# A change to a kernel

A Trainium2 kernel in Tile. Each change is traced through the code before it is run; then its result is given, and at the end why.

## The inputs

From the reference program:

~~~python
D_MODEL = 1024
BATCH = 1
SEQ = 256
DEPTH = 1
MEM_LEN = 256
CHUNK = 64
ML_HEADS = 4
ML_DV = D_MODEL // ML_HEADS
ML_DQK = ML_DV // 2
ML_QK_W = ML_HEADS * ML_DQK
ML_V_W = ML_HEADS * ML_DV
GDN_DK = 128
GDN_DV = 128
GDN_QK_HEADS = D_MODEL // GDN_DK
GDN_V_HEADS = 2 * GDN_QK_HEADS
GDN_QK_W = GDN_QK_HEADS * GDN_DK
GDN_V_W = GDN_V_HEADS * GDN_DV
GDN_CONV_CH = 2 * GDN_QK_W + GDN_V_W
CONV_K = 4
XA_HEADS = 4
XA_DH = D_MODEL // XA_HEADS
N_EXPERTS = 32
TOP_K = 4
D_EXPERT = D_MODEL
SWIGLU_LIMIT = 7.0
SWIGLU_ALPHA = 1.702
MOE_BLOCK = 256
DN_ALPHA = (2 * DEPTH) ** 0.25
DN_BETA = (8 * DEPTH) ** -0.25
LN_EPS = 1e-5
RMS_EPS = 1e-6
IN_SPLITS = (ML_QK_W, ML_QK_W, ML_V_W, ML_V_W, 2 * ML_HEADS,
             GDN_CONV_CH, GDN_V_W, GDN_V_HEADS, GDN_V_HEADS, D_MODEL, D_MODEL)
IN_W = sum(IN_SPLITS)
kernel_name = 'hybrid_mlstm_gdn_xattn_moe_deepnorm'
~~~

The reference program's inputs, by name, type and shape:

~~~text
x: float32 [1, 256, 1024]
mem: float32 [1, 256, 1024]
ln_in_g: float32 [1024]
ln_in_b: float32 [1024]
w_in: float32 [1, 1024, 11304]
ml_gate_bias: float32 [1, 8]
ml_norm_g: float32 [1, 1024]
gdn_conv_w: float32 [1, 4, 4096]
gdn_a_log: float32 [1, 16]
gdn_dt_bias: float32 [1, 16]
gdn_norm_g: float32 [1, 128]
w_branch_ml: float32 [1, 1024, 1024]
w_branch_gdn: float32 [1, 2048, 1024]
w_mix_out: float32 [1, 1024, 1024]
ln1_g: float32 [1, 1024]
ln1_b: float32 [1, 1024]
xa_wq: float32 [1, 1024, 1024]
xa_wk: float32 [1, 1024, 1024]
xa_wv: float32 [1, 1024, 1024]
xa_wo: float32 [1, 1024, 1024]
ln2_g: float32 [1, 1024]
ln2_b: float32 [1, 1024]
w_router: float32 [1, 1024, 32]
b_router: float32 [1, 32]
w_gu: float32 [1, 32, 1024, 2048]
b_gu: float32 [1, 32, 2048]
w_dn: float32 [1, 32, 1024, 1024]
b_dn: float32 [1, 32, 1024]
ln3_g: float32 [1, 1024]
ln3_b: float32 [1, 1024]
~~~

## The kernel

This version passes the check below. Parts that the changes do not touch are left out, as marked.

~~~python
from contextlib import ExitStack
import concourse.bass as bass
import concourse.tile as tile
from concourse import mybir
from concourse._compat import with_exitstack
F32 = mybir.dt.float32
F32R = mybir.dt.float32r
BF16 = mybir.dt.bfloat16
I32 = mybir.dt.int32
U32 = mybir.dt.uint32
AF = mybir.ActivationFunctionType
OP = mybir.AluOpType
AX = mybir.AxisListType
PSUM = bass.MemoryType.PSUM
DRAM = bass.MemoryType.DRAM
S = 256
D = 1024
KT = 8
CH = 64
NCH = S // CH
HQ = 8
HV = 16
MH = 4
NE = 32
CAP = 64
ALPHA = 2.0 ** 0.25
NEG = -1.0e30
SPIN = (6, 5)
RING = 23
ORD = "qqqkqkkkvvvvvvvvmmmmmmmm"
JY = 2
FILL = ["", "", "g", "", "u", ""]
IY = 4
R1 = 9
GB = 2
GR = 0
GK = 1
KD = (1, 0, 1, 0, 1, 1, 0, 1)
KS = 10
DS = 6
LN1Y = 2
GM_PRE = 3
R0 = 2
LY = 3
LY0 = 2
LY1 = 1
RY = [1, 0, 1, 2, 1, 2]
LK = 2
# ... lines 49 to 51 left out
    def __init__(self, w2d, r0, c0, x, tm=False, first=True, last=True, evac=None, before=None, after=None):
        self.w2d, self.r0, self.c0, self.x, self.tm = w2d, r0, c0, x, tm
        self.first, self.last, self.evac, self.before, self.after = first, last, evac, before, after
        self.ps, self.half_evac = None, None
@with_exitstack
def tile_layer(ctx: ExitStack, tc: tile.TileContext, A, out, stop=None):
# ... lines 58 to 62 left out
    const = ctx.enter_context(tc.tile_pool(name="const", bufs=1))
    keep = ctx.enter_context(tc.tile_pool(name="keep", bufs=1))
    dram = ctx.enter_context(tc.tile_pool(name="dram", bufs=1, space=DRAM))
    pctx = ctx.enter_context(ExitStack())
    psum = pctx.enter_context(tc.tile_pool(name="psum", bufs=1, space=PSUM))
    sm = ctx.enter_context(tc.tile_pool(name="small", bufs=2))
    rctx = ctx.enter_context(ExitStack())
    wpool = rctx.enter_context(tc.tile_pool(name="wpool", bufs=1, side="right"))
    act1 = rctx.enter_context(tc.tile_pool(name="act1", bufs=6, side="right"))
    tctx = ctx.enter_context(ExitStack())
    TMP = [tctx.enter_context(tc.tile_pool(name="tmp", bufs=9, side="right"))]
    lctx = ctx.enter_context(ExitStack())
    act2 = lctx.enter_context(tc.tile_pool(name="act2", bufs=9))
    mk_pool = lctx.enter_context(tc.tile_pool(name="mix_small", bufs=1))
    def ps_proj(name):
        return psum.tile([128, 512], F32, name=name, tag="pp", bufs=3)
    def ps_misc(name):
        return psum.tile([128, 512], F32, name=name, tag="pt", bufs=5)
    def a1(shape, dt, name):
        return act1.tile(shape, dt, name=name, tag="a1")
    def a2(shape, dt, name):
        return act2.tile(shape, dt, name=name, tag="a2")
    def t2(shape, name, dt=F32):
        return TMP[-1].tile(shape, dt, name=name, tag="t2")
    def bcast_row(dst, ap1d):
        nc.gpsimd.dma_start(dst, bass.AP(tensor=ap1d.tensor, offset=ap1d.offset, ap=[[0, 128], [1, D]]))
    def dump(t):
        nc.sync.dma_start(out[0].rearrange("(t p) d -> p t d", p=128), t)
    blocks = []
    sides = []
    def load(b, by_cols=False):
        b.raw = wpool.tile([128, KT, 256], F32, name="w_raw", tag="w_raw", bufs=2)
        b.hi, b.lo = [], []
        for c in range(2 if by_cols else 0):
            cs = slice(c * 128, (c + 1) * 128)
            nc.sync.dma_start(b.raw[:, :, cs],
                              b.w2d[b.r0:b.r0 + D, b.c0 + c * 128:b.c0 + (c + 1) * 128].rearrange("(k p) c -> p k c", p=128))
        for kh in range(0 if by_cols else 2):
            r0 = b.r0 + kh * 512
            nc.sync.dma_start(b.raw[:, 4 * kh:4 * kh + 4],
                              b.w2d[r0:r0 + 512, b.c0:b.c0 + 256].rearrange("(k p) c -> p k c", p=128))
    def split_part(b, c):
        if b.tm:
            shape, raw = [128, 4, 256], b.raw[:, 4 * c:4 * c + 4]
        else:
            shape, raw = [128, KT, 128], b.raw[:, :, c * 128:(c + 1) * 128]
        sp = wpool.tile([128, 2] + shape[1:], F32R, name="w_sp", tag="w_sp", bufs=4)
        hi, lo = sp[:, 0], sp[:, 1]
        nc.scalar.copy(hi, raw)
        nc.vector.tensor_sub(lo, raw, hi)
        b.hi.append(hi)
        b.lo.append(lo)
# ... lines 115 to 135 left out
    def step_sides():
        for g in list(sides):
            try:
                next(g)
            except StopIteration:
                sides.remove(g)
    def drain(g):
        if g in sides:
            for _ in g:
                pass
            sides.remove(g)
    def spawn(g):
        sides.append(g)
        try:
            next(g)
        except StopIteration:
            sides.remove(g)
        return g
    def run_blocks(seq, ahead=()):
        full = list(seq) + list(ahead)
        def get(i):
            return full[i] if i < len(full) else None
# ... lines 158 to 184 left out
    def evac_now(gen):
        for _ in gen:
            pass
    ident = const.tile([128, 128], F32, name="ident")
    imj = mk_pool.tile([128, 128], F32, name="imj")
    nc.gpsimd.iota(imj, pattern=[[1, 128]], base=0, channel_multiplier=-1, allow_small_or_imprecise_dtypes=True)
    nc.vector.tensor_scalar(ident, imj, 0.0, None, op0=OP.is_equal)
    ones = const.tile([128, 128], F32, name="ones")
    nc.vector.memset(ones, 1.0)
    eps_ln = const.tile([128, 1], F32, name="eps_ln")
    nc.vector.memset(eps_ln, 1e-5)
    tri = const.tile([128, 128], BF16, name="tri")
    nc.gpsimd.tensor_scalar(tri, imj, 0.0, None, op0=OP.is_gt)
    ones_b = const.tile([128, 128], BF16, name="ones_b")
    nc.gpsimd.memset(ones_b, 1.0)
    eps_rms = const.tile([128, 1], F32, name="eps_rms")
# ... lines 201 to 204 left out
    hres = keep.tile([128, 2, D], F32, name="hres")
    def affine_col(dst, src, g, b, on_act):
        if on_act:
            nc.scalar.activation(dst, src, AF.Identity, bias=b, scale=g)
        else:
            nc.vector.tensor_scalar(dst, src, g, b, op0=OP.mult, op1=OP.add)
# ... lines 211 to 226 left out
    def gen_affine(gb, g, b, n):
        bcast_row(gb[:, 0], g)
        bcast_row(gb[:, 1], b)
        for _ in range(n):
            yield
        for t in range(2):
            yield
            nc.vector.tensor_mul(hres[:, t], hres[:, t], gb[:, 0])
            yield
            nc.vector.tensor_add(hres[:, t], hres[:, t], gb[:, 1])
    def small_params():
        P = {}
# ... lines 239 to 241 left out
        rb = P["rb"] = mk_pool.tile([128, 2], F32, name="rb")
        nc.gpsimd.memset(rb, 0.0)
        def col(dst, ap, off, n, step):
            nc.gpsimd.dma_start(dst, bass.AP(tensor=ap.tensor, offset=ap.offset + off, ap=[[step, n], [1, 1]]))
# ... lines 246 to 250 left out
        P["smif"] = mk_pool.tile([128, KT, 8], F32, name="smif")
        P["sgab"] = mk_pool.tile([128, KT, 32], F32, name="sgab")
# ... lines 253 to 260 left out
    P = small_params()
# ... lines 262 to 265 left out
    mask128 = mk_pool.tile([128, 128], F32, name="mask128")
    nc.vector.tensor_scalar(mask128, imj, 0.0, NEG, op0=OP.is_lt, op1=OP.mult)
    mask_t = mk_pool.tile([128, CH], F32, name="mask_t")
    mask_n = mk_pool.tile([128, CH], F32, name="mask_n")
# ... lines 270 to 273 left out
    sel_m = mk_pool.tile([32 + MH, MH, 128], F32R, name="sel_m")
    sel_t = a2([48, HQ * 128 + S], F32R, "sel_p")
    sel_p = sel_t[:, :HQ * 128].rearrange("r (h a j) -> r h a j", h=HQ, a=2)
    r16 = mk_pool.tile([16, 2, HQ], F32, name="r16")
    nc.vector.tensor_copy(r16, ident[:16, :16].rearrange("r (p h) -> r p h", p=2))
    rst = mk_pool.tile([96, 2, 3, HQ], F32, name="rst")
# ... lines 280 to 282 left out
    sgn = mk_pool.tile([128, 1], F32, name="sgn")
# ... lines 284 to 296 left out
    kT_d = dram.tile([128, KT * S], F32, name="kT_d")
    memT_d = dram.tile([2, 128, KT * S], F32R, name="memT_d")
    C = {}
    def gen_ln_in():
        st = sm.tile([128, 2, 2, 6], F32, name="ln_st0")
        mv = sm.tile([128, 2, 4], F32, name="ln_mv0")
# ... lines 303 to 316 left out
        gbc = mk_pool.tile([128, 16], F32, name="gbc_in")
# ... lines 318 to 323 left out
    def ev_xk(u):
        def f(ps):
            nc.scalar.copy(kT_sp[:, 2 * u:2 * u + 2], ps)
            if u == 3:
                for i, m in enumerate((memT_hi, memT_lo)):
                    nc.gpsimd.dma_start(memT_d[i], m.rearrange("p k t -> p (k t)"))
                nc.gpsimd.dma_start(kT_d, kT_sp.rearrange("p k t -> p (k t)"))
            return
            yield
        return f
    def gen_rows0():
        fac = C["fac"] = mk_pool.tile([128, 1], F32, name="fac")
# ... lines 336 to 348 left out
        cw = C["cw"] = mk_pool.tile([128, 4, 32], F32, name="cw")
        nc.vector.tensor_copy(cw, pv[:, 0:128].rearrange("p (j t) -> p j t", j=4))
        ng = C["ng"] = mk_pool.tile([128, 9], F32, name="ng")
# ... lines 352 to 354 left out
    def gen_rows():
        rb, fac = P["rb"], C["fac"]
        ps = ps_misc("ps_small")
# ... lines 358 to 361 left out
        stack = C["stack"] = mk_pool.tile([96, S], F32, name="stack")
        nc.vector.memset(stack, 0.0)
        L = slice(64, 112)
        R = a2([128, 8, S], F32, "row_tmp")
# ... lines 366 to 406 left out
        gcol = C["gcol"] = mk_pool.tile([128, NCH, 3, HQ], F32, name="gcol")
        nc.vector.tensor_copy(gcol, pg)
        edec = C["edec"] = mk_pool.tile([128, NCH, HQ], F32, name="edec")
        nc.vector.tensor_sub(edec, gcol[:, :, 2], gcol[:, :, 0])
        nc.scalar.activation(edec, edec, AF.Exp)
        egam = C["egam"] = mk_pool.tile([128, NCH, HQ], F32, name="egam")
# ... lines 413 to 420 left out
        mcs = C["mcs"] = mk_pool.tile([32 + MH, S], F32R, name="mcs")
# ... lines 422 to 437 left out
        egt = C["egt"] = mk_pool.tile([128, NCH, HV], F32, name="egt")
        nc.scalar.activation(egt, pe1, AF.Exp)
        mflo = C["mflo"] = mk_pool.tile([128, 2, MH], F32, name="mflo")
        nc.scalar.activation(mflo, pc[:, :, 1], AF.Exp, scale=-1.0)
        mcol = C["mcol"] = mk_pool.tile([128, 2, MH], F32, name="mcol")
# ... lines 443 to 466 left out
    kq, vP, kdt = [], [], []
    ss = mk_pool.tile([128, NCH, 16], F32, name="ss")
    one_col = mk_pool.tile([128, 63], F32, name="one_col")
    nc.gpsimd.memset(one_col, 0.0)
    nc.gpsimd.memset(one_col[:, 31:32], 1.0)
    ss_sel = mk_pool.tile([64, 8, 2], F32, name="ss_sel")
# ... lines 473 to 476 left out
    b2 = mk_pool.tile([128, NCH, HQ], F32, name="b2")
    begam = mk_pool.tile([128, NCH, HQ], F32, name="begam")
    rbeta = mk_pool.tile([128, NCH, HQ], F32, name="rbeta")
    def conv_taps(ps, ch0):
        cw = C["cw"]
        y = t2([128, 2, S], "cv_y")
        for c in range(2):
            nc.scalar.activation(y[:, c], ps[:, c], AF.Copy, scale=cw[:, 3, ch0 + c:ch0 + c + 1])
        for j in range(1, 4):
            for c in range(2):
                nc.vector.scalar_tensor_tensor(y[:, c, j:], ps[:, c, :S - j], cw[:, 3 - j, ch0 + c:ch0 + c + 1],
                                               y[:, c, j:], op0=OP.mult, op1=OP.add)
        return y
# ... lines 490 to 537 left out
    def gen_kk():
        e_t, e_n, gcol = C["e_t"], C["e_n"], C["gcol"]
        yield
        t = sm.tile([128, NCH, HQ], F32, name="b2_t")
# ... lines 542 to 559 left out
    def gen_inv():
        a_n = C["e_n"]
        an2 = a_n.rearrange("p h c j -> p (h c) j")
        a_d = dram.tile([4, 32, 32, 32], F32, name="a_d")
# ... lines 564 to 586 left out
        xt_d = dram.tile([4, 32, 32, 32], F32, name="xt_d")
        x_d = dram.tile([2, 32, 32, 32], F32, name="x_d")
# ... lines 589 to 640 left out
    oss = mk_pool.tile([128, NCH, HQ], F32, name="oss")
    def gen_scan():
# ... lines 643 to 646 left out
        for c in range(NCH):
            V = {}
            def key_state(g):
                gs = slice(4 * g, 4 * g + 4)
                p = ps_misc("ps_ks").rearrange("p (h d) -> p h d", h=4)
                for k in range(4):
                    for par in range(2):
                        nc.tensor.matmul(p[par * 64:par * 64 + 64, k], kq[g][:, k, c, 0], st[:, 4 * g + k, par],
                                         start=True, stop=True)
                t1 = t2([128, 4, 128], "sc_t")
                nc.vector.tensor_mul(t1, p, begam[:, c, gs][:, :, None].to_broadcast([128, 4, 128]))
                nc.vector.tensor_sub(vP[g][:, :, c], vP[g][:, :, c], t1)
            def solve(g):
# ... lines 660 to 665 left out
                V[g] = t2([128, 4, 128], "vn")
                nc.scalar.copy(V[g], p)
                if c:
                    p = ps_misc("ps_qs").rearrange("p (h d) -> p h d", h=4)
                    for k in range(4):
                        for par in range(2):
                            nc.tensor.matmul(p[par * 64:par * 64 + 64, k], kq[g][:, k, c, 1], st[:, 4 * g + k, par],
                                             start=True, stop=True)
                    nc.vector.tensor_mul(vP[g][:, :, c], p, egam[:, c, gs][:, :, None].to_broadcast([128, 4, 128]))
# ... lines 675 to 719 left out
        t = sm.tile([128, NCH, HQ], F32, name="os_t")
# ... lines 721 to 735 left out
    M = {}
    def ev_mqk(u):
        def f(ps):
            if "qk" not in M:
                M["qk"] = a1([128, 2, MH, S], F32, "mqk")
            nc.scalar.activation(M["qk"][:, u // 2, 2 * (u % 2):2 * (u % 2) + 2], ps, AF.Copy,
                                 scale=1.0 if u < 2 else 128.0 ** -0.5)
            return
            yield
        return f
    def ev_mv(u):
        def f(ps):
            if "v" not in M:
                M["v"] = a1([128, 2, MH, 256], F32, "mvt")
            nc.scalar.copy(M["v"][:, :, u], ps)
            return
            yield
        return f
    def gen_mlstm():
        mqk, mvt, mc, mcol, mflo = M["qk"], M["v"], C["mcs"], C["mcol"], C["mflo"]
        hm = M["h"] = a1([128, 2, D], F32, "hm")
        v4 = mk_pool.tile([128, 3, MH, 2], F32, name="ml_v")
        E = {}
# ... lines 759 to 805 left out
    def ev_gm(u):
        def f(ps):
            if "gm" not in M:
                M["gm"] = a1([128, KT, S], F32, "gm")
            nc.scalar.activation(M["gm"][:, 2 * u:2 * u + 2], ps, AF.Sigmoid)
            return
            yield
        return f
    def ev_mo(u):
        def f(ps):
            drain(M["gen"])
            if "hT" not in M:
                M["hT"] = (a1([128, KT, S], F32R, "hmT_hi"), a1([128, KT, S], F32R, "hmT_lo"))
            hi, lo = M["hT"]
# ... lines 820 to 831 left out
            ks = slice(2 * u, 2 * u + 2)
            nc.scalar.copy(hi[:, ks], sg)
            nc.vector.tensor_sub(lo[:, ks], sg, hi[:, ks])
        return f
    def ev_yml(u):
        def f(ps):
            m = M["gm"][:, 2 * u:2 * u + 2]
            nc.vector.tensor_mul(m, m, ps)
            return
            yield
        return f
    og = []
    def ev_gz(u):
        def f(ps):
            drain(C["scan"])
            if len(og) <= u // 4:
                og.append((a2([128, KT, S], F32R, f"og_hi{u // 4}"), a2([128, KT, S], F32R, f"og_lo{u // 4}")))
            sg = t2([128, 2, S], "gate_s")
            nc.scalar.activation(sg, ps, AF.Silu)
            hi, lo = og[u // 4]
            ks = slice(2 * (u % 4), 2 * (u % 4) + 2)
            nc.vector.tensor_mul(sg, sg, C["oT"][u // 4][:, ks])
            yield
            nc.scalar.copy(hi[:, ks], sg)
            nc.vector.tensor_sub(lo[:, ks], sg, hi[:, ks])
        return f
    mT = []
    def ev_gg(u):
        def f(ps):
            if "gg" not in M:
                M["gg"] = a1([128, 4, 2, S], F32, "gg")
            nc.scalar.activation(M["gg"][:, u], ps, AF.Sigmoid)
            return
            yield
        return f
    def ev_yg(u):
        def f(ps):
            if not mT:
                mT.extend([a1([128, KT, S], F32R, "mT_hi"), a1([128, KT, S], F32R, "mT_lo")])
            sg = M["gg"][:, u]
            ks = slice(2 * u, 2 * u + 2)
            for c in range(2):
                nc.vector.tensor_mul(sg[:, c], sg[:, c], ps[c])
            nc.vector.tensor_add(sg, sg, M["gm"][:, ks])
            nc.scalar.copy(mT[0][:, ks], sg)
            nc.vector.tensor_sub(mT[1][:, ks], sg, mT[0][:, ks])
            return
            yield
        return f
    LN = {}
    def ev_res(which, u):
        def f(ps, t=slice(0, 2)):
            if which not in LN:
                LN[which] = (sm.tile([128, 2, 4, 6], F32, name=f"ln_st{which}"), sm.tile([128, 2, 4], F32, name=f"ln_mv{which}"))
            cs = slice(u * 256, (u + 1) * 256)
            nc.vector.scalar_tensor_tensor(hres[:, t, cs], hres[:, t, cs], ALPHA, ps, op0=OP.mult, op1=OP.add)
            for i in (range(2) if isinstance(t, slice) else [t]):
                nc.vector.bn_stats(LN[which][0][:, i, u], hres[:, i, cs])
            return
            yield
        return f
    def ev_norm(which):
        def f(ps, t):
            for _ in ev_res(which, 3)(ps, t):
                pass
            st, mv = LN[which]
            nc.vector.bn_aggr(mv[:, t, 0:2], st[:, t])
            nc.scalar.activation(mv[:, t, 2:3], mv[:, t, 1:2], AF.Sqrt, bias=eps_ln)
            nc.vector.reciprocal(mv[:, t, 3:4], mv[:, t, 2:3])
            nc.vector.tensor_scalar(hres[:, t], hres[:, t], mv[:, t, 0:1], mv[:, t, 3:4], op0=OP.subtract, op1=OP.mult)
        return f
# ... lines 903 to 911 left out
    for b in ORD:
        conv.append({"q": q_b, "k": k_b, "v": v_b, "m": side_m}[b].pop(0))
    gm_b = [Block(w_in, 0, GM0 + u * 256, xh, evac=ev_gm(u)) for u in range(4)]
    ph2 = gm_b[:GM_PRE] + [Block(w_in, 0, MO0 + u * 256, xh, evac=ev_mo(u)) for u in range(4)] + gm_b[GM_PRE:]
# ... lines 916 to 919 left out
    for u in range(4):
        br.append(Block(wbg, 0, u * 256, None, last=False))
        br.append(Block(wbg, 1024, u * 256, None, first=False, evac=ev_yg(u)))
    mix = [Block(A["w_mix_out"][0], 0, u * 256, None, tm=True, evac=ev_res(1, u) if u < 3 else None) for u in range(4)]
    mix[3].half_evac = ev_norm(1)
# ... lines 925 to 929 left out
    def spin(n):
        for _ in range(n):
            nc.tensor.matmul(idle[:, :128], ident, ident, start=True, stop=True)
# ... lines 933 to 938 left out
    for i, ps in enumerate(trs):
        ks = slice(2 * i, 2 * i + 2)
        nc.scalar.copy(memT_hi[:, ks], ps)
        nc.vector.tensor_sub(memT_lo[:, ks], ps, memT_hi[:, ks])
        if i == 1:
# ... lines 944 to 949 left out
    def start_kk():
        def g():
            yield from gen_kk()
            yield from gen_inv()
            while C.get("v_done", 0) < HQ:
                yield
            yield from gen_scan()
        C["scan"] = spawn(g())
    conv[KS].before = start_kk
    def start_decay():
        spawn(gen_decay())
    conv[DS].before = start_decay
    run_blocks(conv, ph2[:2])
    for g in list(sides):
        if g is not C["scan"]:
            drain(g)
    M["gen"] = spawn(gen_mlstm())
    run_blocks(ph2, yml[:2])
    for g in list(sides):
        if g is not C["scan"]:
            drain(g)
    for b in yml:
# ... lines 972 to 975 left out
    run_blocks(gz, br[:2])
    for g in list(sides):
        drain(g)
    for u in range(4):
        br[2 * u].x = og[0]
        br[2 * u + 1].x = og[1]
    run_blocks(br, mix[:2])
    for g in list(sides):
        drain(g)
    for b in mix:
        b.x = mT
    XA = {}
    def load_mem2():
        for i in range(2):
            XA["m"] = XA.get("m", ()) + (a1([128, KT, S], F32R, f"memT2_{i}"),)
            nc.gpsimd.dma_start(XA["m"][i].rearrange("p k t -> p (k t)"), memT_d[i])
# ... lines 992 to 995 left out
    run_blocks(mix, xv_b[:2])
    for g in list(sides):
        drain(g)
    for b in xv_b:
# ... lines 1000 to 1002 left out
    TMP.append(rctx.enter_context(tc.tile_pool(name="tmp2", bufs=6, side="right", reuse_waits="tile")))
    late = ctx.enter_context(tc.tile_pool(name="late", bufs=1, reuse_waits="tile"))
    ring1 = ctx.enter_context(tc.tile_pool(name="ring1", bufs=R1, reuse_waits="tile"))
    xctx = ctx.enter_context(ExitStack())
    xa2 = xctx.enter_context(tc.tile_pool(name="xa2", bufs=3, reuse_waits="tile"))
    def ax(shape, dt, name):
        return xa2.tile(shape, dt, name=name, tag="ax")
    W = {"n": 0, "pool2": None, "t": {}}
    LOADS = [(0, i) for i in range(8)]
    for e in range(1, NE + 1):
        LOADS += [(e, i) for i in range(8) if e < NE] + [(e - 1, i) for i in range(8, 12)]
    def load_expert_tile():
        n = W["n"]
        if n >= NE * 12:
            return
        W["n"] += 1
        e, i = LOADS[n]
        r = n if n < RING - 1 else (list(range(8)) + [RING - 1] + list(range(8, RING - 1)))[(n - RING + 1) % RING]
        if r < R1:
            w = ring1.tile([128, 2 * D], F32, name="ew1", tag="ew1")
        elif r < R1 + 6:
            w = a1([128, 2 * D], F32, "ew2")
        elif r < R1 + 8:
            w = wpool.tile([128, 2 * D], F32, name="ew3", tag="w_raw", bufs=2)
        elif r < R1 + 12:
            w = wpool.tile([128, 2 * D], F32, name="ew4", tag="w_sp", bufs=4)
        else:
            w = W["pool2"].tile([128, 2 * D], F32, name="ew5", tag="ew5")
        if i < 8:
            nc.sync.dma_start(w, A["w_gu"][0, e, i * 128:(i + 1) * 128, :])
        else:
            k = i - 8
            for q in range(2) if n == NE * 12 - 1 else [slice(0, 2)]:
                nc.sync.dma_start(w.rearrange("p (k c) -> p k c", k=2)[:, q],
                                  A["w_dn"][0, e, k * 256:(k + 1) * 256, :].rearrange("(p k) c -> p k c", k=2)[:, q])
        W["t"][e, i] = w
    gbr = late.tile([32, 128], F32, name="gbr")
    for i, nm in enumerate(("ln1_g", "ln1_b", "ln2_g", "ln2_b")):
        nc.gpsimd.dma_start(gbr[8 * i:8 * i + 8], A[nm].rearrange("o (k p) -> (o k) p", p=128))
    gbc = late.tile([128, 32], F32, name="gbc")
    wr = late.tile([128, KT, NE], F32, name="wr")
    nc.gpsimd.dma_start(wr, A["w_router"][0].rearrange("(k p) e -> p k e", p=128))
    br = late.tile([1, NE], F32, name="br")
    nc.gpsimd.dma_start(br, A["b_router"])
    bgu = late.tile([128, 512], F32, name="bgu")
    for g in range(4):
        nc.gpsimd.dma_start(bgu[g * 32:(g + 1) * 32], A["b_gu"][0, :, g * 512:(g + 1) * 512])
    bdn = late.tile([128, 512], F32, name="bdn")
# ... lines 1051 to 1053 left out
    io32 = late.tile([128, NE], F32, name="io32")
    nc.gpsimd.iota(io32, pattern=[[1, NE]], base=0, channel_multiplier=0, allow_small_or_imprecise_dtypes=True)
    io64 = late.tile([128, CAP], F32, name="io64")
    nc.gpsimd.iota(io64, pattern=[[1, CAP]], base=1, channel_multiplier=0, allow_small_or_imprecise_dtypes=True)
    def affine2(dst, src, k, on_act):
        affine_col(dst, src, gbc[:, 16 + k:17 + k], gbc[:, 24 + k:25 + k], on_act)
    def gen_ln1():
        pg2 = ps_misc("ps_g2")
        nc.tensor.transpose(pg2[:, :32], gbr, ident[:32, :32])
        nc.vector.tensor_copy(gbc, pg2[:, :32])
        hi = XA["h_hi"] = a1([128, KT, S], F32R, "h1T_hi")
        lo = XA["h_lo"] = a1([128, KT, S], F32R, "h1T_lo")
        for _ in range(LN1Y):
            yield
        yield from transpose_split(hres, hi, lo, gbc)
        kT = XA["kT"] = a1([128, KT, S], F32, "kT")
        nc.gpsimd.dma_start(kT.rearrange("p k t -> p (k t)"), kT_d)
        yield from gen_affine(ax([128, 2, D], F32, "ln1_gb"), A["ln1_g"], A["ln1_b"], 6)
    RT = {}
    def gen_router():
# ... lines 1074 to 1077 left out
        rb = RT["b"] = late.tile([128, 1], F32, name="rbias")
        nc.vector.memset(rb, 0.0)
        nc.vector.tensor_copy(rb[:NE], pb[:NE, 0:1])
        id4 = RT["id4"] = late.tile([128, NE], F32, name="id4")
        nc.vector.tensor_reduce(id4, ident.rearrange("p (g e) -> p e g", g=4), axis=AX.X, op=OP.add)
        RT["w"] = wr
        nc.vector.tensor_mul(wr, wr, gbc[:, 16:24][:, :, None].to_broadcast([128, KT, NE]))
        yield
        dg = RT["dg"] = [t2([128, 4, 128], "diag") for _ in range(2)]
        for k in range(KT):
            nc.vector.tensor_scalar(dg[k // 4][:, k % 4], ident, gbc[:, 16 + k:17 + k], ALPHA, op0=OP.mult, op1=OP.mult)
            if k % 2:
                yield
    def ev_xv(u):
        def f(ps):
            if "v" not in XA:
                XA["v"] = a1([128, 2, D], F32, "xv")
            nc.scalar.copy(XA["v"][:, :, u * 256:(u + 1) * 256], ps)
            return
            yield
        return f
    def attention(hd, q):
        kT = XA["kT"]
        if "o" not in XA:
            XA["o"] = (ax([128, KT, S], F32R, "xoT_hi"), ax([128, KT, S], F32R, "xoT_lo"))
        pss = ps_misc("ps_xs").rearrange("p (t m) -> p t m", t=2)
        pb = t2([128, 2, S], "x_p")
        v4 = sm.tile([128, 2, 4], F32, name="x_v")
# ... lines 1106 to 1120 left out
        pT = t2([128, 2, S], "x_pT")
        nc.scalar.copy(pT, ppt)
        yield
        po = ps_misc("ps_xo").rearrange("p (d t) -> p d t", d=2)
# ... lines 1125 to 1128 left out
        ks = slice(2 * hd, 2 * hd + 2)
        nc.scalar.copy(XA["o"][0][:, ks], po)
        nc.vector.tensor_sub(XA["o"][1][:, ks], po, XA["o"][0][:, ks])
    def ev_xq(u):
        def f(ps):
            q = t2([128, 2, S], "x_q")
            nc.scalar.activation(q, ps, AF.Copy, scale=1.0 / 16.0)
            yield
            yield from attention(u, q)
        return f
# ... lines 1139 to 1141 left out
    def fetch(to):
        def f():
            if W["n"] < to:
                load_expert_tile()
        return f
    def fetch_all(to):
        def f():
            while W["n"] < to:
                load_expert_tile()
        return f
    for i, b in enumerate(xv_b[:3] + xq_b[:3] + xv_b[3:] + xq_b[3:]):
        b.before = fetch_all(min(2 * i + 2, i + 3, R1 - 1) if i < 7 else 2 + R1)
    g_ln1 = spawn(gen_ln1())
    att = xq_b[:3] + xv_b[3:] + xq_b[3:]
    run_blocks(xv_b[:3], att[:2])
    while "kT" not in XA:
        next(g_ln1)
    for b in xq_b:
# ... lines 1160 to 1164 left out
        b.ps = [(ps_proj if b is wo_b[0] else ps_misc)("ps_proj%d" % c)[:, :256] for c in range(2)]
    load(wo_b[2])
    fetch_all(4 + R1)()
    for c in range(2):
        split_part(wo_b[1], c)
# ... lines 1170 to 1172 left out
    load(wo_b[3])
    fetch_all(6 + R1)()
    half(wo_b[1], 0, range(6))
    step_sides()
    split_part(wo_b[2], 0)
    half(wo_b[1], 1, range(6))
    for g in list(sides):
        drain(g)
    wo_b[2].ps = [(ps_misc if c else ps_proj)("ps_proj%d" % c)[:, :256] for c in range(2)]
# ... lines 1182 to 1194 left out
    evac_now(ev_res(2, 2)(wo_b[2].ps[1], 1))
    wo_b[3].ps = [ps_proj("ps_proj%d" % c)[:, :256] for c in range(2)]
    half(wo_b[3], 0)
    ev_norm(2)(wo_b[3].ps[0], 0)
    half(wo_b[3], 1)
    fetch_all(12 + R1)()
    xctx.close()
    moe = ctx.enter_context(tc.tile_pool(name="moe", bufs=1, reuse_waits="tile"))
    W["pool2"] = ctx.enter_context(tc.tile_pool(name="ring4", bufs=RING - 12 - R1, reuse_waits="tile"))
    zT = W["pool2"].tile([128, KT, S], F32, name="zT", tag="ew5")
    fetch_all(RING - 1)()
    z = hres
    def to_zT(t, ps2):
        for kq in range(2):
            ps = ps2[kq].rearrange("p (k t) -> p k t", k=4)
            for k in range(4):
                kk = 4 * kq + k
                nc.tensor.transpose(ps[:, k], z[:, t, kk * 128:(kk + 1) * 128], ident)
            (nc.vector.tensor_copy if t and kq else nc.scalar.copy)(zT[:, 4 * kq:4 * kq + 4, t * 128:(t + 1) * 128], ps)
    def logits(t, ps):
        for k in range(KT):
            q = slice(k % 4 * NE, k % 4 * NE + NE)
            nc.tensor.matmul(ps[q, 0:128], RT["w"][:, k], zT[:, k, t * 128:(t + 1) * 128], start=k < 4, stop=k >= 4,
                             tile_position=(0, k % 4 * NE))
        row = t2([128, 128], "lg_r")
        nc.scalar.activation(row, ps[:, 0:128], AF.Identity, bias=RT["b"])
        LT.append(row)
    LT = []
    def logits_t(t, ps):
        nc.tensor.matmul(ps[:, 256:256 + NE], LT[t], RT["id4"], start=True, stop=True)
        return ps[:, 256:256 + NE]
    to_zT(0, [ps_misc("ps_zT") for _ in range(2)])
    ev_norm(2)(wo_b[3].ps[1], 1)
    pctx.close()
    psum = ctx.enter_context(tc.tile_pool(name="psum2", bufs=1, space=PSUM, reuse_waits="tile"))
    pacc = [[psum.tile([128, 512], F32, name=f"pacc{t}{n}") for n in range(2)] for t in range(2)]
    def ps_x(name):
        return psum.tile([128, 512], F32, name=name, tag="px", bufs=2)
    def ps_gu(name):
        return psum.tile([128, 512], F32, name=name, tag="pgu", bufs=2)
    top = moe.tile([128, 2, 8], F32, name="top")
    tix = moe.tile([128, 2, 8], U32, name="tix")
    oh4 = moe.tile([128, 2, 4, NE], F32, name="oh4")
    rtb = moe.tile([128, 2, NE], BF16, name="rtb")
    def residual(t, n):
        for k in range(4):
            nc.tensor.matmul(pacc[t][n][:, k * 128:(k + 1) * 128], zT[:, 4 * n + k, t * 128:(t + 1) * 128],
                             RT["dg"][n][:, k], start=k == 0, stop=False, skip_group_check=True)
    def gu_bias(e, i):
        w = ps_gu("ps_u" if i else "ps_g")
        for n in range(2):
            g = 2 * i + n
            nc.tensor.matmul(w[n * 64:n * 64 + 64],
                             ident[g * 32:(g + 1) * 32, g * 32 + e:g * 32 + e + 1].to_broadcast([NE, CAP]),
                             bgu[g * 32:(g + 1) * 32], start=True, stop=False,
                             tile_position=(g * 32, n * 64))
        return w
    gu0 = []
    BR = [mybir.EngineType.PE, mybir.EngineType.DVE, mybir.EngineType.Activation, mybir.EngineType.Pool, mybir.EngineType.SP]
    def fill(i):
        for c in FILL[i]:
            if c in "gu":
                gu0.append(gu_bias(0, "gu".index(c)))
            else:
                residual(*divmod(int(c), 2))
    pos = moe.tile([128, 2, NE], F32, name="pos")
    EB = 2
    XG = {}
    def selection(b, t):
        if b not in XG:
            XG[b] = (moe.tile([128, 2, EB, CAP], F32, name="oh"), moe.tile([128, KT, EB, CAP], F32, name="xg"), {})
        nc.vector.tensor_tensor(XG[b][0][:, t], io64[:, None, :].to_broadcast([128, EB, CAP]),
                                pos[:, t, b * EB:(b + 1) * EB][:, :, None].to_broadcast([128, EB, CAP]), op=OP.is_equal)
    def gathered(b, t, ks):
        oh, xg, ps = XG[b]
        for k in ks:
            if k // 4 not in ps:
                ps[k // 4] = ps_x("ps_xg").rearrange("p (k e) -> p k e", k=4)
            nc.tensor.matmul(ps[k // 4][:, k % 4], z[:, t, k * 128:(k + 1) * 128], oh[:, t].rearrange("p e s -> p (e s)"),
                             start=t == 0 and k % 4 == 0, stop=t == 1, skip_group_check=True)
        if t:
            for k in ks:
                affine2(xg[:, k].rearrange("p e s -> p (e s)"), ps[k // 4][:, k % 4], k, bool(k % 2))
    def gather(b):
        for t in range(2):
            selection(b, t)
        for kp in range(2):
            for t in range(2):
                gathered(b, t, range(4 * kp, 4 * kp + 4))
    pp = pacc[1][1][:, :3 * NE].rearrange("p (t e) -> p t e", t=3)
    def choose(t, lg):
        nc.vector.max(top[:, t], lg)
        nc.vector.max_index(tix[:, t], top[:, t], lg)
        nc.vector.tensor_tensor(oh4[:, t], io32[:, None, :].to_broadcast([128, 4, NE]),
                                tix[:, t, 0:4][:, :, None].to_broadcast([128, 4, NE]), op=OP.is_equal)
        with nc.allow_low_precision("counts of 0 and 1"):
            nc.vector.tensor_reduce(rtb[:, t], oh4[:, t].rearrange("p k e -> p e k"), axis=AX.X, op=OP.add)
    def slots(t):
        nc.tensor.matmul(pp[:, t], tri, rtb[:, t], start=not t, stop=True, skip_group_check=True)
        nc.vector.scalar_tensor_tensor(pos[:, t], pp[:, t], 1.0, rtb[:, t], op0=OP.add, op1=OP.mult)
        selection(0, t)
    lgp = ps_x("ps_lg")
# ... lines 1297 to 1306 left out
    fill(2)
    nc.tensor.matmul(pp[:, 1], ones_b, rtb[:, 0], start=True, stop=False, skip_group_check=True)
    if GB == 0:
        gathered(0, 0, range(4, 8))
# ... lines 1311 to 1319 left out
    def gather_rest():
        if GB == 3:
            gathered(0, 0, range(4, 8))
        gathered(0, 1, range(4, 8))
        for t in range(2):
            nc.tensor.matmul(pp[:, 2], ones_b, rtb[:, t], start=not t, stop=bool(t), skip_group_check=True)
        nc.scalar.copy(cnt, pp[:, 2])
    cnt = moe.tile([128, NE], F32, name="cnt")
    if GR < 0:
        gather_rest()
    w4 = moe.tile([128, 2, 4], F32, name="w4")
    wsum = moe.tile([128, 2, 2], F32, name="wsum")
    gate = moe.tile([128, 2, NE], F32, name="gate")
    ov = moe.tile([128, NE], F32, name="ov")
    zr32 = moe.tile([128, NE], F32, name="zr32")
    rank = moe.tile([128, NE], F32, name="rank")
    nov = moe.tile([1, 1], I32, name="nov")
    gov = moe.tile([128, 2, NE], F32, name="gov")
    def gates():
        nc.vector.tensor_tensor(w4, top[:, :, 0:4], top[:, :, 0:1].to_broadcast([128, 2, 4]), op=OP.subtract)
        nc.scalar.activation(w4, w4, AF.Exp)
        nc.vector.tensor_reduce(wsum[:, :, 0], w4, axis=AX.X, op=OP.add)
        nc.vector.reciprocal(wsum[:, :, 1], wsum[:, :, 0])
        nc.vector.tensor_mul(w4, w4, wsum[:, :, 1:2].to_broadcast([128, 2, 4]))
        for t in range(2):
            nc.vector.tensor_mul(oh4[:, t], oh4[:, t], w4[:, t][:, :, None].to_broadcast([128, 4, NE]))
        nc.vector.tensor_reduce(gate, oh4.rearrange("p t k e -> p t e k"), axis=AX.X, op=OP.add)
        nc.vector.tensor_scalar(ov, cnt, float(CAP), None, op0=OP.is_gt)
        nc.vector.memset(zr32, 0.0)
        nc.vector.tensor_tensor_scan(rank, zr32, ov, 0.0, op0=OP.add, op1=OP.add)
        nc.vector.tensor_copy(nov, rank[0:1, NE - 1:NE])
        nc.vector.scalar_tensor_tensor(gov, pos, float(CAP), gate, op0=OP.is_gt, op1=OP.mult)
    def gates_transposed():
        pgt = ps_x("ps_gT")
        gT = t2([128, S], "gT")
        g2 = t2([128, 2, 2, 64], "g2")
        nc.vector.memset(g2, ALPHA)
        nc.vector.tensor_copy(g2[:, :, :, 0:NE], gate[:, :, None, :].to_broadcast([128, 2, 2, NE]))
        for t in range(2):
            nc.tensor.transpose(pgt[:, t * 128:(t + 1) * 128], g2[:, t].rearrange("p a e -> p (a e)"), ident)
        nc.vector.tensor_copy(gT, pgt[:, :S])
        return gT
    def swiglu(pg, pu, own=None):
        g, sg, u = own or [t2([128, 512], "sw_" + c) for c in "gsu"]
        nc.vector.tensor_scalar(g, pg, 7.0, None, op0=OP.min)
        nc.scalar.activation(sg, g, AF.Sigmoid, scale=1.702)
        nc.vector.tensor_scalar(u, pu, 7.0, -7.0, op0=OP.min, op1=OP.max)
        nc.vector.scalar_tensor_tensor(g, u, 1.0, g, op0=OP.add, op1=OP.mult)
        nc.vector.tensor_mul(g, g, sg)
        return g
    def combine(e, ct, y, ts=range(2)):
        for t in ts:
            for n in range(2):
                q = slice(n * 64, n * 64 + 64)
                nc.tensor.matmul(pacc[t][n], ct[q, t * 128:(t + 1) * 128], y[q], start=False, stop=e == NE - 1,
                                 skip_group_check=True)
    gbl = gbr[0:16]
    st3 = moe.tile([128, 2, 2, 6], F32, name="ln_st3")
    mv3 = moe.tile([128, 2, 2], F32, name="ln_mv3")
    sd3 = moe.tile([128, 2], F32, name="ln_sd3")
    nb3 = moe.tile([128, 1], F32, name="ln_nb3")
    def last_norm(gb3, yo):
        def stats(t, n):
            nc.vector.bn_stats(st3[:, t, n], pacc[t][n])
            if n:
                nc.vector.bn_aggr(mv3[:, t], st3[:, t])
                nc.scalar.activation(sd3[:, t:t + 1], mv3[:, t, 1:2], AF.Sqrt, bias=eps_ln)
        def scaled(t, n):
            ns = slice(n * 512, (n + 1) * 512)
            nc.vector.scalar_tensor_tensor(yo[:, t, ns], pacc[t][n], mv3[:, t, 0:1], gb3[:, 0, ns],
                                           op0=OP.subtract, op1=OP.mult)
        def shifted(t, n):
            ns = slice(n * 512, (n + 1) * 512)
            nc.vector.scalar_tensor_tensor(yo[:, t, ns], yo[:, t, ns], sd3[:, t:t + 1], gb3[:, 1, ns],
                                           op0=OP.mult, op1=OP.add)
        def store(t, n):
            ns = slice(n * 512, (n + 1) * 512)
            nc.sync.dma_start(out[0, t * 128:(t + 1) * 128, ns], yo[:, t, ns])
# ... lines 1398 to 1402 left out
        v = yo[:, 0, 0:512]
        nc.scalar.activation(v, pacc[0][0], AF.Identity, bias=nb3, scale=sd3[:, 0:1])
        nc.gpsimd.tensor_mul(v, v, gb3[:, 0, 0:512])
        nc.gpsimd.tensor_add(v, v, gb3[:, 1, 0:512])
# ... lines 1407 to 1416 left out
    def overflow(n_ov, cur, ovt, brow, ovw, ovx):
        hT, aT = ovt[:, 0], ovt[:, 1]
        sel = moe.tile([128, NE], F32, name="ov_sel")
        gc = moe.tile([128, 4], F32, name="ov_gc")
        scr = moe.tile([128, NE], F32, name="ov_scr")
        eid = moe.tile([1, 1], I32, name="ov_eid")
        with tc.If(n_ov > 0, preferred_fallthrough_block=True, label="ov"), tc.For_i(0, n_ov, 1):
# ... lines 1424 to 1433 left out
            for t in range(2):
# ... lines 1435 to 1440 left out
                for j in range(2):
# ... lines 1442 to 1455 left out
                    for b in range(4):
                        nc.tensor.transpose(pa[:, b * 128:(b + 1) * 128], a[:, b * 128:(b + 1) * 128], ident)
                    nc.scalar.copy(aT[:, 4 * j:4 * j + 4].rearrange("p b s -> p (b s)"), pa)
                py = [ps_gu("ov_y0"), ps_gu("ov_y1")]
                for k in range(KT):
# ... lines 1461 to 1465 left out
                for n in range(2):
                    ysb = ovx[:, 2 + n]
                    nc.scalar.activation(ysb, py[n], AF.Copy, scale=gc[:, t:t + 1])
                    nc.vector.tensor_add(pacc[t][n], pacc[t][n], ysb)
    def front(e):
        oh, xg = XG[e // EB][:2]
# ... lines 1472 to 1474 left out
        def gated():
            for t in range(2):
                nc.vector.tensor_scalar(og[:, t], oh[:, t, ei:ei + 1].to_broadcast([128, 2, CAP]),
                                        gate[:, t, e:e + 1], None, op0=OP.mult)
# ... lines 1479 to 1481 left out
        for k in range(KT):
            for w, c0 in ((pg, 0), (pu, D)):
                for n in range(2):
                    nc.tensor.matmul(w[n * 64:n * 64 + 64], xg[:, k, ei], wt[e, k][:, c0 + n * 512:c0 + (n + 1) * 512],
                                     start=False, stop=k == KT - 1)
            if e == 0:
                if k == GR:
                    gather_rest()
                if k == GK:
                    gates()
                    gated()
            if e == 0 and k == 4:
                gT = gates_transposed()
        if e == 0:
            for t in range(2):
                for n in range(2):
                    if str(2 * t + n) not in "".join(FILL):
                        residual(t, n)
        a = swiglu(pg, pu)
        if e == 0:
            for t in range(2):
                for n in range(2):
                    q = slice(n * 64, n * 64 + 33)
                    nc.tensor.matmul(pacc[t][n], gT[q, t * 128:(t + 1) * 128], bdn[q], start=False, stop=False,
                                     skip_group_check=True)
        return a, og
    def turn(a):
        pa = ps_x("ps_aT")
        av = a.rearrange("p (h q j) -> p h j q", h=2, j=2)
        for b in range(4):
            nc.tensor.transpose(pa[:, b * 128:(b + 1) * 128], av[:, b // 2, b % 2], ident)
        aT = t2([128, 4, 2, CAP], "aT")
        nc.scalar.copy(aT.rearrange("p b n s -> p (b n s)"), pa)
        return aT
    def scatter(og):
        pc = ps_x("ps_ct")
        for t in range(2):
            nc.tensor.transpose(pc[:, t * 128:(t + 1) * 128], og[:, t].rearrange("p a s -> p (a s)"), ident)
        ct = t2([128, S], "ct")
        nc.vector.tensor_copy(ct, pc[:, :S])
        return ct
    def down(e, aT, py, ks=range(KT)):
        wt = W["t"]
        for k in ks:
            wd = wt[e, 8 + k // 2].rearrange("p (k c) -> p k c", k=2)[:, k % 2]
            for n in range(2):
                nc.tensor.matmul(py[n * 64:n * 64 + 64], aT[:, k % 4, k // 4], wd[:, n * 512:(n + 1) * 512],
                                 start=k == 0, stop=k == KT - 1)
    def rows_out(py, last=False):
        y = t2([128, 512], "y")
        nc.scalar.copy(y[:, :256] if last else y, py[:, :256] if last else py)
        if last:
            nc.vector.tensor_copy(y[:, 256:], py[:, 256:])
        return y
    aT = ct = None
    for e in range(NE):
        while W["n"] < min(NE * 12, 12 * e + 8 + RING - (e == 0)):
            load_expert_tile()
        if e == NE // 2:
            n_ov = nc.values_load(nov[0:1, 0:1], min_val=0, max_val=NE)
            cur = moe.tile([128, 1], F32, name="cur")
            nc.vector.memset(cur, 1.0)
        if e == NE - 4:
            for i, (nm, q) in enumerate((("ln3_g", 8), ("ln3_b", 4), ("ln3_b", 4))):
                row = A[nm].rearrange("o (k p) -> (o k) p", p=128)
                nc.sync.dma_start(gbl[8 * min(i, 1) + 4 * max(i - 1, 0):][:q], row[4 * max(i - 1, 0):][:q])
        if e == NE - 1:
            break
# ... lines 1550 to 1559 left out
        ct = scatter(og)
        if e % EB == EB - 1 and e + 1 < NE:
            gather(e // EB + 1)
    gb3 = W["pool2"].tile([128, 2, D], F32, name="ln3_gb", tag="ew5")
    for i in range(4):
        pb = ps_x("ps_gb")
        for k in range(4):
            r = 4 * i + k
            nc.tensor.matmul(pb[:, k * 128:(k + 1) * 128], ident[0:16, r:r + 1].to_broadcast([16, 128]), gbl,
                             start=True, stop=True)
        nc.scalar.copy(gb3[:, i // 2, (i % 2) * 512:(i % 2 + 1) * 512], pb)
    def old_w(shape, name):
        return wpool.tile(shape, F32, name=name, tag="w_sp", bufs=4)
# ... lines 1573 to 1579 left out
    py = ps_x("ps_y")
# ... lines 1581 to 1584 left out
    py = ps_x("ps_y")
# ... lines 1586 to 1589 left out
    yo = wpool.tile([128, 2, D], F32, name="yo", tag="w_raw", bufs=2)
    last_norm(gb3, yo)
_INS = ['x', 'mem', 'ln_in_g', 'ln_in_b', 'w_in', 'ml_gate_bias', 'ml_norm_g', 'gdn_conv_w', 'gdn_a_log',
# ... lines 1593 to 1595 left out
def kernel(**inputs):
# ... lines 1597 to 1603 left out
    for name in _INS:
        a = _np.ascontiguousarray(inputs[name])
        arrays[f"in_{name}_dram"] = a
        aps[name] = nc.dram_tensor(f"in_{name}_dram", a.shape, _mybir.dt.from_np(a.dtype), kind="ExternalInput").ap()
    out = nc.dram_tensor("out_0_dram", (1, S, D), _mybir.dt.from_np(_np.dtype("float32")), kind="ExternalOutput").ap()
# ... lines 1609 to 1613 left out
~~~

## The check

Each version is built for the chip and then run in the instruction-level simulator with its race detector on. The run must end, and the outputs must be finite and agree with the reference within bounds. A version can fail by a data race, a semaphore race, a deadlock, NaN or inf, wrong values, a read of memory that it has not written, or a refusal by the build. The simulator fills memory that was never written with NaN and refuses most reads of bytes that still belong to an earlier tile. Tile gives a tile its slot at its first write; tiles of one tag take their slots in the order in which the code first writes them, while other ready work may be reordered; a deadlock over slots is found when the kernel is built.

## Change 1, to the kernel above

~~~diff
--- before.py
+++ after.py
@@ -1017,7 +1017,7 @@
             return
         W["n"] += 1
         e, i = LOADS[n]
-        r = n if n < RING - 1 else (list(range(8)) + [RING - 1] + list(range(8, RING - 1)))[(n - RING + 1) % RING]
+        r = n % RING
         if r < R1:
             w = ring1.tile([128, 2 * D], F32, name="ew1", tag="ew1")
         elif r < R1 + 6:
@@ -1201,22 +1201,27 @@
     xctx.close()
     moe = ctx.enter_context(tc.tile_pool(name="moe", bufs=1, reuse_waits="tile"))
     W["pool2"] = ctx.enter_context(tc.tile_pool(name="ring4", bufs=RING - 12 - R1, reuse_waits="tile"))
-    zT = W["pool2"].tile([128, KT, S], F32, name="zT", tag="ew5")
-    fetch_all(RING - 1)()
+    fetch_all(RING)()
     z = hres
+    top = moe.tile([128, 2, 8], F32, name="top")
+    tix = moe.tile([128, 2, 8], U32, name="tix")
+    oh4 = moe.tile([128, 2, 4, NE], F32, name="oh4")
+    rtb = moe.tile([128, 2, NE], BF16, name="rtb")
+    zT = [[], []]
     def to_zT(t, ps2):
         for kq in range(2):
+            zT[t].append(t2([128, 4, 128], "zT"))
             ps = ps2[kq].rearrange("p (k t) -> p k t", k=4)
             for k in range(4):
                 kk = 4 * kq + k
                 nc.tensor.transpose(ps[:, k], z[:, t, kk * 128:(kk + 1) * 128], ident)
-            (nc.vector.tensor_copy if t and kq else nc.scalar.copy)(zT[:, 4 * kq:4 * kq + 4, t * 128:(t + 1) * 128], ps)
+            (nc.vector.tensor_copy if t and kq else nc.scalar.copy)(zT[t][kq], ps)
     def logits(t, ps):
         for k in range(KT):
             q = slice(k % 4 * NE, k % 4 * NE + NE)
-            nc.tensor.matmul(ps[q, 0:128], RT["w"][:, k], zT[:, k, t * 128:(t + 1) * 128], start=k < 4, stop=k >= 4,
+            nc.tensor.matmul(ps[q, 0:128], RT["w"][:, k], zT[t][k // 4][:, k % 4], start=k < 4, stop=k >= 4,
                              tile_position=(0, k % 4 * NE))
-        row = t2([128, 128], "lg_r")
+        row = oh4[:, t].rearrange("p k e -> p (k e)")
         nc.scalar.activation(row, ps[:, 0:128], AF.Identity, bias=RT["b"])
         LT.append(row)
     LT = []
@@ -1232,13 +1237,9 @@
         return psum.tile([128, 512], F32, name=name, tag="px", bufs=2)
     def ps_gu(name):
         return psum.tile([128, 512], F32, name=name, tag="pgu", bufs=2)
-    top = moe.tile([128, 2, 8], F32, name="top")
-    tix = moe.tile([128, 2, 8], U32, name="tix")
-    oh4 = moe.tile([128, 2, 4, NE], F32, name="oh4")
-    rtb = moe.tile([128, 2, NE], BF16, name="rtb")
     def residual(t, n):
         for k in range(4):
-            nc.tensor.matmul(pacc[t][n][:, k * 128:(k + 1) * 128], zT[:, 4 * n + k, t * 128:(t + 1) * 128],
+            nc.tensor.matmul(pacc[t][n][:, k * 128:(k + 1) * 128], zT[t][n][:, k],
                              RT["dg"][n][:, k], start=k == 0, stop=False, skip_group_check=True)
     def gu_bias(e, i):
         w = ps_gu("ps_u" if i else "ps_g")
@@ -1488,15 +1489,13 @@
                 if k == GR:
                     gather_rest()
                 if k == GK:
+                    for t in range(2):
+                        for n in range(2):
+                            residual(t, n)
                     gates()
                     gated()
             if e == 0 and k == 4:
                 gT = gates_transposed()
-        if e == 0:
-            for t in range(2):
-                for n in range(2):
-                    if str(2 * t + n) not in "".join(FILL):
-                        residual(t, n)
         a = swiglu(pg, pu)
         if e == 0:
             for t in range(2):
@@ -1535,7 +1534,7 @@
         return y
     aT = ct = None
     for e in range(NE):
-        while W["n"] < min(NE * 12, 12 * e + 8 + RING - (e == 0)):
+        while W["n"] < min(NE * 12, 12 * e + 8 + RING):
             load_expert_tile()
         if e == NE // 2:
             n_ov = nc.values_load(nov[0:1, 0:1], min_val=0, max_val=NE)
~~~

### Trace

1. The diff, hunk by hunk.
 - `r = n % RING`: the slot class of each expert tile (tags ew1, a1, w_raw, w_sp, ew5).
 - `zT = W["pool2"].tile(...)` goes, and `fetch_all(RING - 1)` becomes `fetch_all(RING)`: tag ew5.
 - `top`, `tix`, `oh4`, `rtb` are declared earlier, still in `moe`.
 - `zT` becomes four `t2([128, 4, 128], "zT")` tiles; `to_zT`, `logits` and `residual` index `zT[t][kq]`.
 - `row` becomes a view of `oh4[:, t]`; the t2 tile `lg_r` goes.
 - The four `residual(t, n)` calls move from the end of `front(0)` to `k == GK`, before `gates()`; the FILL test goes.
 - The loading bound loses `- (e == 0)`.

2. Slot classes. RING = 23, R1 = 9. r 0..8 is ring1 (bufs 9), 9..14 a1 (6), 15..16 w_raw (2), 17..20 w_sp (4), 21..22 ew5 (bufs = 23 - 12 - 9 = 2). Up to n = 21 the old code also gave r = n, so every `fetch_all` up to `12 + R1` = 21 is unchanged. n = 22 used to go to r = 0; it now goes to r = 22, the ew5 slot that zT held. Two ew5 tiles, 21 and 22, meet two bufs, with no third claimant at that point. The sum 9 + 6 + 2 + 4 + 2 = 23 fits.

3. Does a load displace a tile whose use comes too late? LOADS puts gu(0) at n = 0..7, gu(e) at 12e-4..12e+3 for e ≥ 1, and dn(e) at 12e+16..12e+19. Tile n now displaces n - 23 in every class.
 - e = 0: loads reach n = 30, displacing 0..7, which is gu(0), read by `front(0)`. The old bound 30 stopped at n = 29, and its n = 22..29 displaced the same 0..7. The removed `- (e == 0)` is therefore the one tile that moved into the initial fetch.
 - e = 1: loads reach n = 42, displacing up to 19: gu(1) is 8..15 and dn(0) is 16..19.
 - e = 15: up to n = 210, displacing up to 187: gu(15) is 176..183, dn(14) is 184..187.
 - e = 30: the bound is min(384, 391) = 384, and n = 383 displaces 360, in gu(30).
 The order of `front` and `down` inside the loop is partly left out. The old list also displaced n - 23 for n ≥ 31, with the same bound for e ≥ 1, so the demand on those unseen lines is identical. Nothing new has to be free earlier.

4. The tail. `gb3` is the next ew5 tile. The last ew5 loads are n = 366 (366 % 23 = 21) and 367 (r = 22), both dn(29), spent before the last expert. The old mapping put n = 375, in gu(31), in r = 22; that one is now in ring1 (375 % 23 = 7). `gb3` takes the slot of 366. w_raw: 383 has r = 15 and 361 has r = 16; `yo` follows 383 and takes the slot of 361, in gu(30). w_sp last holds 362..365. Both are as under the old list, where r = 15 also fell on n = 383 and r = 17 on 362.

5. Does t2 run out? `TMP[-1]` is tmp2 with bufs = 6. Held from `gen_router`: `dg`, two tiles, until the last `residual`. Added: four zT tiles. 2 + 4 = 6, exactly full. Attention's `x_q`, `x_p` and `x_pT` have all their readers ahead of `to_zT`, since `for g in list(sides): drain(g)` runs there, so they release without needing any later tile. A zT tile is 4 * 128 * 4 = 2048 bytes, the size of the `[128, 2, S]` tiles of that tag, so no slot grows.

6. Is a seventh t2 tile first written while those six are held? `lg_r` would have been one; it now lives in oh4. `choose`, `slots`, `selection`, `gathered` and `gates` write moe tiles only. `gT` and `g2` come at k == 4, `swiglu`'s three after the loop. For e = 0 `og` is written by `gated()`, after the residuals at k == GK = 1; where it is allocated is left out, but a slot is taken at first write. The four residual calls are the last readers of all zT and dg tiles. Lines 1297 to 1306 and 1311 to 1319 are left out; no printed helper usable there takes t2 except the changed ones. The full pool therefore drains before its next demand.

7. Can those residual matmuls themselves wait on anything behind them? They need zT and dg, both written earlier, and the pacc banks. `pp` aliases `pacc[1][1][:, :96]`, and `residual(1, 1)` starts with `start=k == 0`. The Trainium skill's PSUM page says that such a matmul clears the bits of the whole bank, and here it also overwrites the counts. Readers of `pp`: `slots` (before `front`) and `nc.scalar.copy(cnt, pp[:, 2])` in `gather_rest`. GR = 0 and GK = 1, so the cnt copy precedes in program order, and Tile orders the write after that read. `gates` reads `cnt` and `pos`, not `pp`. Columns k = 1..3 find cleared bits and overwrite. The `bdn` matmuls with start=False still follow. No cycle: by data the cnt copy depends only on `rtb` matmuls, issued before the residuals.

8. Dropping the FILL test: FILL is `["", "", "g", "", "u", ""]`, with no digits, so all four residuals were issued in `front(0)` before and each is issued once now.

9. oh4 as the logits row. `oh4[:, t]` is [128, 4, 32], flattened to [128, 128] fp32, contiguous. ACT writes all of it with `AF.Identity`; `logits_t` reads it as a stationary SBUF operand against `id4`. `choose(t, lg)` needs the result of that matmul through `max_index` before it writes `oh4[:, t]`, so the overwrite follows by data as well as by the tracked write after read. The two t halves are disjoint. `rtb` and `gates` read oh4 only after `choose`.

10. zT indices. Old `zT[:, kk, t*128:...]` is now `zT[t][kk // 4][:, kk % 4]`. `logits` uses `k // 4, k % 4`; `residual(t, n)` uses `zT[t][n][:, k]` for old `4 * n + k`. Each copy moves [128, 4, 128] from PSUM to an equal shape, by ACT or DVE, both of which may read PSUM. All columns are written before any read, for either t.

11. Earlier declaration of the moe tiles: same pool, same names and sizes. oh4 is first written earlier than before, over space that `xctx` gave back; the reuse waits of `moe` are Tile's to place, as for zT in ring4 earlier.

12. Weighing. The riskiest access is the fully occupied t2 tag: two dg and four zT tiles in six slots. It is closed by the `residual(t, n)` loop standing before `gates(); gated()` and by `row = oh4[:, t]...`. The ring arithmetic comes out even, and the pacc overwrite comes after `nc.scalar.copy(cnt, pp[:, 2])`. No fault was found; the residual doubt is an unseen t2 use between `to_zT` and k == 1. The forecast is a pass.

Verdict before the run: it passes the check (chance of passing: 88 in 100).

### Result

The version passed the check. It also gave the right result on a Trainium2 chip.

## Why change 1 passed

A near version deadlocked:

~~~text
DeadlockException: Deadlock detected!
Tile ohg_6730 (needed by I-6763, InstTensorScalarPtr from kernel.py::1478) is waiting for a slot of tag 't2' of pool 'tmp2' (bufs=6); all of that tag's slots are held by diag_6474, diag_6475, zT_6597, zT_6603, zT_6636, zT_6642.
Tile ew1_6724 (needed by I-6725, InstDMACopy from kernel.py::1036) is waiting for a slot of tag 'ew1' (without tag= or offset=, a tile's tag is its name) of pool 'ring1' (bufs=9); all of that tag's slots are held by ew1_5871, ew1_5931, ew1_6011, ew1_6189, ew1_6714, ew1_6716, ew1_6718, ew1_6720, ew1_6722.
If the tiles on a line above must be live at the same time, raise bufs= for their tag or give some of them another tag.
[cut]
~~~

From that version to this one:

~~~diff
--- before.py
+++ after.py
@@ -1490,13 +1490,11 @@
                     gather_rest()
                 if k == GK:
+                    for t in range(2):
+                        for n in range(2):
+                            residual(t, n)
                     gates()
                     gated()
             if e == 0 and k == 4:
                 gT = gates_transposed()
-        if e == 0:
-            for t in range(2):
-                for n in range(2):
-                    if str(2 * t + n) not in "".join(FILL):
-                        residual(t, n)
         a = swiglu(pg, pu)
         if e == 0:
~~~

The tightest place is tag `t2` of `tmp2`, with `bufs=6`. Two `diag` tiles and the four new `zT` tiles fill it, and `residual` is the last reader of all six. `gated()` at `k == GK`, with GK = 1, first writes a seventh `t2` tile. The added `residual(t, n)` loop stands before `gates()` and `gated()`, so every reader of the six is issued before that write and slots come free.

The near version issued the residuals after the k loop. Its message says so: `ohg_6730`, needed by I-6763, an InstTensorScalarPtr (likely the `nc.vector.tensor_scalar` in `gated()`), waits while `diag_6474`, `diag_6475`, `zT_6597`, `zT_6603`, `zT_6636` and `zT_6642` hold all slots.

The `ew1` line fits a PE stopped after k = 4, likely at the transposes in `gates_transposed()`, whose `g2` needs `t2` too. Five `ew1` names run from 6714 to 6722 and four are older, which matches gu(0) tiles 0 to 4 released and tile 5 not. The residuals stood behind that point.

The deciding rule, that a first write in a tag whose slots are all held waits until the reads and writes of a tile in one of them are issued and done, fits the code and the message.

The trace in hindsight. The forecast was right. Steps 5 and 6 decided it: the six tiles of the 2 + 4 = 6 count are the holders that the near version's message names, and the residual calls standing ahead of `gated()` are what the diff from that version adds. Step 6 has one slip: `choose`, `slots`, `selection`, `gathered` and `gates` "write moe tiles only" is false, since `slots` writes `pp` and `gathered` writes `ps_x` tiles, both PSUM; none takes `t2`. Step 3 has another: dn(e) at 12e+16..12e+19 holds only up to e = 30, since no gu tiles come before dn(31) in the last round of LOADS, so dn(31) is n = 380..383; no conclusion rests on it. The other ring numbers in steps 2 to 4 recount correctly.

Step 3 left the order of `front` and `down` to omitted lines, step 6 left the allocation of `og` and unseen `t2` uses open, and step 11 guessed at the space under `oh4`. The pass settles these for this build; the message also shows that the gated tile, `ohg`, lies in `t2`.

To carry over. When long-lived tiles are moved into a shared tag, count the live tiles against `bufs` and check that their last readers are issued before the next first write in that tag, including on an engine whose earlier instructions may depend on that write.
